# A change to a kernel

A Trainium2 kernel in raw Bass. Each change is traced through the code before it is run; then its result is given, and at the end why.

## The inputs

From the reference program:

~~~python
D_MODEL = 1024
BATCH = 1
SEQ = 256
DEPTH = 4
N_MIXERS = 3
HEAD_DIM = 64
RMS_EPS = 1e-6
NSA_HEADS = 16
NSA_GROUPS = 4
NSA_REP = NSA_HEADS // NSA_GROUPS
NSA_KV = NSA_GROUPS * HEAD_DIM
CMP_BLOCK = 32
CMP_STRIDE = 16
CMP_HIDDEN = 256
SLC_BLOCK = 64
SLC_TOPK = 16
WINDOW = 512
WIN_QBLOCK = 128
NSA_Q_CHUNK = 64
NSA_IN = NSA_HEADS * HEAD_DIM + 6 * NSA_KV + 3 * NSA_HEADS
NSA_SPLITS = [NSA_HEADS * HEAD_DIM + i * NSA_KV for i in range(7)]
MOBA_HEADS = 16
MOBA_BLOCK = 256
MOBA_TOPK = 3
MOBA_Q_CHUNK = 32
CONV_WIDTH = 3
D_FF = -(-8 * D_MODEL // (3 * 256)) * 256
DEPTH_2 = 2
MEM_LEN = 256
N_MIXERS_2 = 2
N_LAYERS_A = (DEPTH_2 + 1) // 2
N_LAYERS_B = DEPTH_2 // 2
MEM_HEADS = 4
MEM_HEAD_DIM = 128
MEM_W = MEM_HEADS * MEM_HEAD_DIM
CHUNK = 128
A_WIDTH = D_MODEL
A_GROUPS = 8
A_GROUP_DIM = A_WIDTH // A_GROUPS
MLA_HEADS = 8
Q_LORA = 512
KV_LORA = 256
NOPE_DIM = 128
ROPE_DIM = 64
V_DIM = 128
QK_DIM = NOPE_DIM + ROPE_DIM
ROPE_BASE = 10000.0
Q_BLOCK = 128
def setup_inputs(seed=0):
    out = dict(first_inputs(seed))
    for name, value in second_inputs(seed + 1).items():
        if name != "x":
            out[name + "_2"] = value
    return out
def setup_inputs(seed=0):
    import zlib
    import numpy as np
    out = dict(_drawn_inputs(seed))
    spreads = {}
    factors = {'mem_norm_g_2': 3.344,
     'mem_qn_g_2': 4.887,
     'mem_kn_g_2': 3.466,
     'a_ln_b_2': 2.711,
     'b_q_norm_g_2': 3.79,
     'b_qn_g_2': 3.256,
     'b_kn_g_2': 5.362,
     'moe_b_group_2': 3.065,
     'moe_b_expert_2': 3.12}
    for name, (base, spread) in spreads.items():
        noise = np.random.default_rng([zlib.crc32(name.encode()), seed]).standard_normal(out[name].shape)
        drawn = base * np.exp(spread * noise) if base else spread * noise
        out[name] = __import__('jax').numpy.asarray(drawn.astype(out[name].dtype))
    for name, factor in factors.items():
        out[name] = (out[name] * factor).astype(out[name].dtype)
    return out
~~~

## The kernel

This version passes the check below. Parts that the changes do not touch are left out, as marked.

~~~python
import math
from contextlib import ExitStack
import concourse.bass as bass
import numpy as np
from concourse import mybir
from concourse.alu_op_type import AluOpType as ALU
F32 = mybir.dt.float32
F32R = mybir.dt.float32r
BF16 = mybir.dt.bfloat16
I32 = mybir.dt.int32
ACT = mybir.ActivationFunctionType
AX = mybir.AxisListType.X
P = 128
T = 2
S = T * P
D = 1024
KD = D // P
PIECE = 2048
RING = 3
LOOKAHEAD = 2
# ... lines 21 to 42 left out
        self.piece = 0
        self.fill = 0
        self.at = 0
# ... lines 46 to 59 left out
        self.job = 0
        self.unit = 0
        self.tables = 0
        self.owed = 0
# ... lines 64 to 78 left out
def build(nc, a, out):
    ctx = ExitStack()
    with ctx:
# ... lines 82 to 85 left out
        bank = [ctx.enter_context(nc.psum_tensor(f"bank{i}", [P, 512], F32)) for i in range(8)]
        raw = sb("raw", [P, RING, PIECE])
        head = sb("head", [P, RING, PIECE], F32R)
# ... lines 89 to 102 left out
        def over_tile(name, shape, at, dt=F32R):
# ... lines 104 to 233 left out
        piece_loaded = [sem(f"piece_loaded{i}") for i in range(RING + 3)]
        head_made = sem("head_made")
        tail_made = sem("tail_made")
        piece_used = sem("piece_used")
        act_z_read = sem("act_z_read")
# ... lines 239 to 246 left out
        rstd_ready = sem("rstd_ready")
# ... lines 248 to 262 left out
        o_ready = sem("o_ready")
# ... lines 264 to 357 left out
        def wait(eng, s, n):
            if not isinstance(n, int) or n > 0:
                eng.wait_ge(s, n)
# ... lines 361 to 365 left out
            return ap.broadcast_to(shape)
        def fills_of(K, gain, first):
# ... lines 368 to 373 stand in the diff
            return fills[slice(*part)] if part else fills
        def walk(e):
            mem_src = lambda t, k: mem[:, t, k * P:(k + 1) * P]
            memory_fill = lambda f: e["prep"](mem_src, KD, G_MEM, "mem", part=(f, f + 1))
# ... lines 378 to 504 left out
            return KD * g + k + 1
# ... lines 506 to 511 stand in the diff
        def probsT_of(u):
# ... lines 513 to 528 left out
        def probT_in(eng, n):
            wait(eng, probT_copied, n + 1)
# ... lines 531 to 541 left out
        def heads_of_64(branch):
            jobs = []
            for n in range(16):
                g = n // NSA_R
                k, side_of = (n // 2, n % 2) if branch is None else (4 * (g // 2) + n % NSA_R, g % 2)
                queries = (q_odd["moba" if branch is None else "nsa"] if side_of else qT)[:, k, :]
                extra = NCMP if branch == 1 else 0
                for t in range(T):
                    nk = (t + 1) * P
                    if branch is None:
                        keys = kT[:, k, 0:nk]
                        at = 2048 + k * P
                    else:
                        keys = key_pairs[:, g // 2, 0:extra + nk] if branch == 1 else kT[:, 12 + g // 2, 0:nk]
                        at = (0, 1792, 2304)[branch] + (g // 2) * P
                    vals = [z[:, kt, at:at + P] for kt in range(t + 1)]
                    jobs.append(dict(scale=None, terms=[(queries[:, t * P:(t + 1) * P], keys)], nk=nk, extra=extra, diag=t, head=n,
                                     v=vals, col=HD * side_of, dv=HD, out=o[:, t, n * HD:(n + 1) * HD],
                                     first=branch != 2,
                                     gate=None if branch is None else gate[:, :, 16 * branch + n]))
            return jobs
# ... lines 563 to 571 left out
        def flips_of_pairs(src, col, dst, n, first=0):
# ... lines 573 to 611 left out
        width_of = []
        raw_slot = []
# ... lines 614 to 630 left out
        nothing = lambda *x, **y: None
# ... lines 632 to 634 left out
        walk(plan | dict(gemm_in=plan_in, gemm_out=lambda w, K, **_: width_of.extend([PIECE] * (K // 2)),
                         glu=lambda units, *x, **_: width_of.extend([PIECE] * (3 * units)),
                         nsa_compress=lambda j: width_of.extend([PIECE] * 4), moe=plan_moe,
                         nsa=lambda j, w, chunk, dst: plan_in(w, 0, KD, [chunk], dst),
                         moba=lambda w, chunk, dst: plan_in(w, 0, KD, [chunk], dst),
                         gmlp=lambda w, chunk, dst: plan_in(w, 0, KD, [chunk], dst),
                         mla=lambda w, chunk, dst, pick: plan_in(w, 8, 2, [chunk], dst)))
        raw_slot.extend(n % RING for n in range(len(raw_slot), len(width_of)))
        raw_turn = [raw_slot[:n + 1].count(raw_slot[n]) for n in range(len(raw_slot))]
        raw_last = [max([m for m in range(n) if raw_slot[m] == raw_slot[n]], default=-1) for n in range(len(raw_slot))]
        def raw_at(n):
            return raw[:, raw_slot[n], :] if raw_slot[n] < RING else raw_extra[raw_slot[n] - RING]
# ... lines 647 to 651 left out
        def _(sp):
# ... lines 653 to 792 left out
            walk(plan | dict(setup=setup, late_setup=late_setup, load_memory=load_memory, gemm_in=gemm_in, gemm_out=gemm_out, glu=glu, nsa_compress=nsa_compress,
                             nsa=lambda j, w, chunk, dst: gemm_in(w, 0, KD, [chunk], dst),
                             moba=lambda w, chunk, dst: gemm_in(w, 0, KD, [chunk], dst),
                             gmlp=lambda w, chunk, dst: gemm_in(w, 0, KD, [chunk], dst),
                             mla=lambda w, chunk, dst, pick: gemm_in(w, 8, 2, [chunk], dst, pick=pick), final_norm=final_norm, moe=moe))
# ... lines 798 to 805 left out
        def _(pe):
# ... lines 807 to 901 left out
            def early_tiles(f, b, ready):
                for s, v in ready:
                    pe.wait_ge(s, v)
                if f == 0:
                    c.split_base = c.split
                    c.single = False
                for q, (k, t) in enumerate([(k, t) for k in (2 * f, 2 * f + 1) for t in range(T)]):
                    ins = nc.tensor.transpose(bank[b][:, q * P:(q + 1) * P], o[:, t, k * P:(k + 1) * P], ident[:, :])
                ins.then_inc(fill_ready, 1)
                c.fill += 1
                c.split += 1
            def out_half(k, t, last, splits, rows=range(2)):
                pe.wait_ge(split_tail, c.split_base + splits)
                pe.wait_ge(tail_made, c.piece + 1)
                s = c.piece % RING
                for kk in rows:
                    for hf in range(2):
                        ins = three(bank[2 * t + hf][:, :], xh[:, k + kk, t * P:(t + 1) * P], xl[:, k + kk, t * P:(t + 1) * P],
                                    lambda r: r[:, s, kk * 1024 + hf * 512:kk * 1024 + hf * 512 + 512], k + kk == 0, False)
                if last:
                    ins.then_inc(piece_used, 1)
                    c.piece += 1
            def out_of(t, last, splits, units=0):
                def run():
                    if units:
                        pe.wait_ge(prob_ready, 2 * (c.job + units))
                    out_half(0, t, last, splits)
                return run
            def gemm_out(w, K, first=0, between=None, begun=None, tiles=None, at={}):
# ... lines 931 to 936 left out
                for k in range(0 if begun is None else 4, K, 2):
# ... lines 938 to 959 left out
                    ins.then_inc(piece_used, 1)
# ... lines 961 to 967 left out
            def glu(units, up, down, loaded=None, ahead=None, between=nothing):
                v0 = c.unit
                def gate_up_piece(k0, slot, first=4):
# ... lines 971 to 977 left out
                    ins.then_inc(piece_used, 1)
# ... lines 979 to 985 left out
                def down_piece(slot, first, final, beside=None):
# ... lines 987 to 1006 left out
                    ins.then_inc(piece_used, 1)
# ... lines 1008 to 1037 left out
                if ahead:
# ... lines 1039 to 1042 left out
                for blocks, dst, m, scale in todo:
                    four(blocks, m, c.flip_reader(act_fill_read, dve_fill_read)[1])
            def flips_copied():
                pe.wait_ge(act_fill_read, c.act_f)
                pe.wait_ge(dve_fill_read, c.dve_f)
            def attend(part, jobs, beside={}):
                flips_copied()
                units = units_of(jobs)
                for i in range(len(units) + 3):
                    if i < len(units):
                        unit, u = units[i], c.job + i
                        s = score_bank(part, u)
                        wait(pe, prob_ready, 2 * (u - 2))
                        for t, (q, (lo, hi)) in enumerate(zip(unit, score_spans(unit))):
                            for m, (lhs, rhs) in enumerate(q["terms"]):
                                ins = nc.tensor.matmul(s[:, lo:hi], lhs, rhs, start=(m == 0), stop=(m == len(q["terms"]) - 1))
                        ins.then_inc(score_ready, 1)
                    if i in beside:
                        beside[i]()
                    if 2 <= i < len(units) + 2:
                        unit, u = units[i - 2], c.job + i - 2
                        pe.wait_ge(prob_ready, 2 * u + 2)
                        probT_in(pe, u - 2)
                        for at in range(0, spans(unit)[1][1], P):
                            ins = nc.tensor.transpose(bank[4 + u % 2][:, at:at + P], probs(u)[:, at:at + P], ident[:, :])
                        ins.then_inc(probT_ready, 1)
                    if i >= 3:
                        unit, u = units[i - 3], c.job + i - 3
                        probT_in(pe, u)
                        wait(pe, o_ready, u)
                        for t, (q, (lo, hi)) in enumerate(zip(unit, spans(unit))):
                            for at in range(lo, hi, P):
                                ins = nc.tensor.matmul(pv_spot(t), probsT_of(u)[:, at:at + P], q["v"][(at - lo) // P],
                                                       start=(at == lo), stop=(at == hi - P))
                        ins.then_inc(pv_ready, 1)
                c.job += len(units)
# ... lines 1079 to 1087 left out
            def nsa_compress(j):
# ... lines 1089 to 1092 left out
                for kind in range(2):
                    for b in range(2):
# ... lines 1095 to 1100 left out
                        ins.then_inc(piece_used, 1)
# ... lines 1102 to 1136 left out
            def nsa(j, w, chunk, dst):
# ... lines 1138 to 1150 left out
                def late_keys():
# ... lines 1152 to 1156 left out
                def probsT(t):
                    def run():
                        pe.wait_ge(cmp_probs, j + 1)
                        for g in range(NSA_G):
                            ins = nc.tensor.transpose(bank[3 - t][:, g * P:(g + 1) * P],
                                                      pc[:, t, g, :, :].rearrange("p r c -> p (r c)"), ident[:, :])
                        ins.then_inc(cmp_probsT, 1)
                    return run
                def output(m):
                    def run():
                        t, f = m // 2, m % 2
                        pe.wait_ge(cmp_probsT_copied, T * (j + 1))
                        if m >= 2:
                            pe.wait_ge(cmp_out_copied, 4 * j + m - 1)
                        for g in (2 * f, 2 * f + 1):
                            ins = nc.tensor.matmul(bank[2 + m % 2][:, (g % 2) * 256:(g % 2) * 256 + 256], pcT[:, t, g, :],
                                                   vbd[:, g, :, :].rearrange("p r d -> p (r d)"), start=True, stop=True)
                        ins.then_inc(cmp_out, 1)
                    return run
                attend("nsa", heads_of_64(1) + heads_of_64(2),
                       {0: first_rows, 1: more_rows((0, 1)), 2: more_rows((2, 3)), 3: chunks_read, 4: late_keys, 15: late_keys_in,
                        21: probsT(0), 23: probsT(1), 25: output(0), 26: output(1), 27: output(2), 28: output(3),
# ... lines 1179 to 1185 stand in the diff
                pe.wait_ge(act_z_read, act_n)
                pe.wait_ge(dve_z_read, dve_n)
                flips(flips_moba()[f])
            def moba(w, chunk, dst):
# ... lines 1190 to 1195 left out
                def values_in():
                    c.chunk_read(False)
                    pe.wait_ge(act_z_read, c.act_z)
                    pe.wait_ge(dve_z_read, c.dve_z)
                attend("moba", heads_of_64(None), {1: values_piece(0, (1, 2, 3)), 2: values_piece(4, range(4)), 8: values_in,
# ... lines 1201 to 1207 stand in the diff
                pass
            def conv_taps(half):
# ... lines 1210 to 1242 left out
            def gmlp(w, chunk, dst):
# ... lines 1244 to 1257 left out
                def mix_last():
                    pe.wait_ge(prob_ready, 2 * (c.job + 4))
# ... lines 1260 to 1282 left out
            def mla(w, chunk, dst, pick):
                def values_in():
# ... lines 1285 to 1290 left out
                flips(flips_mla()[2][6:8])
                chunk_piece(8, 2, 0, chunk[1], (1,))
                pe.wait_ge(act_z_read, c.act_z)
                pe.wait_ge(dve_z_read, c.dve_z)
                attend("mla", heads_of_mla() + scores_of_memory(4),
                       {3: values_in,
                        6: lambda: early_tiles(0, 0, [(o_ready, c.job + 2)]),
# ... lines 1298 to 1304 stand in the diff
                y0 = 8 * i
                def logits(k0):
# ... lines 1307 to 1342 left out
                def gather(g, k0):
# ... lines 1344 to 1348 left out
                    wait(pe, slot_tails, 2 * KD * i + KD * g + k0)
# ... lines 1350 to 1376 left out
                def gate_up_piece(n, half, beside={}):
# ... lines 1378 to 1382 left out
                    for kk in range(4):
# ... lines 1384 to 1388 left out
                        for s in tiles_of(n):
# ... lines 1390 to 1394 left out
                            if kk == 3 and s == tiles_of(n)[-1]:
                                ins.then_inc(piece_used, 1)
# ... lines 1397 to 1453 left out
                def down_piece(n, beside=None):
# ... lines 1455 to 1482 left out
                    ins.then_inc(piece_used, 1)
# ... lines 1484 to 1538 left out
        def _(act):
            c = Tally()
            def make_head(n, width):
                act.wait_ge(piece_loaded[raw_slot[n]], 32 * raw_turn[n])
                wait(act, piece_used, n - RING + 1)
                nc.scalar.activation(head[:, n % RING, 0:width], raw_at(n)[:, 0:width], ACT.Copy).then_inc(head_made, 1)
            def step():
                n = c.piece + LOOKAHEAD
                if n < len(width_of):
                    make_head(n, width_of[n])
                c.piece += 1
            def deferred_step():
# ... lines 1551 to 1556 stand in the diff
            def setup():
                g = rows[:, 0, :]
# ... lines 1559 to 1561 left out
                nc.scalar.activation(gT[:, 0:EARLY], bank[0][:, 0:EARLY], ACT.Copy).then_inc(gains_ready, 1)
                act.wait_ge(gains_ready, 1)
            def late_setup():
                act.wait_ge(gains_banked, 2)
                nc.scalar.activation(gT[:, EARLY:124], bank[7][:, EARLY:124], ACT.Copy)
                nc.scalar.activation(rT[:, 0:88], bank[7][:, 128:216], ACT.Copy).then_inc(gains_ready, 1)
            def last_setup(n):
                act.wait_ge(small_loaded, 16 * 13)
                nc.scalar.activation(wrh, wr[:, :, :, :], ACT.Copy).then_inc(router_heads, 1)
# ... lines 1571 to 1573 left out
            def prep(src, K, gain, source, first=0, part=None):
                if not first and (not part or part[0] == 0):
                    c.at = 0
                if first == 12:
                    act.wait_ge(piece_used, c.piece)
                for k0, n in parts(fills_of(K, gain, first), part):
# ... lines 1580 to 1594 left out
                    if source == "x" and k0 == 1:
                        act.wait_ge(first_loaded, 16)
                        nc.scalar.activation(head[:, 0, 0:1024], raw[:, 0, 0:1024], ACT.Copy).then_inc(first_head, 1)
                if source == "x":
                    act.wait_ge(piece_loaded[0], 32)
                    nc.scalar.activation(head[:, 0, 1024:2048], raw[:, 0, 1024:2048], ACT.Copy).then_inc(head_made, 1)
                    make_head(1, width_of[1])
            def stats(src, width):
                wait(act, h_ready, c.h)
                for t in range(T):
                    n = T * c.norm + t
                    wait(act, squares, n - 1)
                    nc.scalar.activation(junk[:, t, 0:width], src(t), ACT.Square, accum_out=ss[:, n:n + 1]).then_inc(squares, 1)
                c.norm += 1
            def chunk_out(norm, chunk, dst, gelu):
                c0, width = chunk
                act.wait_ge(piece_used, c.piece)
                act.wait_ge(rstd_ready, norm + 1)
                pair = 2 * (c.chunk % 2)
                for t in range(T if gelu else 1):
                    r = T * norm + t
                    y = dst(t, c0, width)
                    nc.scalar.activation(y, as_dst(bank[pair + t][:, 0:width], y), ACT.Gelu if gelu else ACT.Copy, scale=rstd[:, r:r + 1]).then_inc(act_z_read, 1)
# ... lines 1618 to 1633 left out
            def early_heads(f, b):
                def run():
                    act.wait_ge(fill_ready, c.fill + 1)
                    nc.scalar.activation(xh[:, 2 * f:2 * f + 2, :], bank[b][:, :].rearrange("p (k s) -> p k s", k=2), ACT.Copy)\
                        .then_inc(split_head, 1)
                    c.fill += 1
                    c.split += 1
                return run
# ... lines 1642 to 1651 left out
            def glu(units, up, down, loaded=None, ahead=None, between=nothing):
# ... lines 1653 to 1658 left out
                def gated_heads(v, k0=8):
                    for t in range(T):
                        act.wait_ge(gatedT, 2 * v + (t + 1))
                        nc.scalar.activation(xh[:, k0:k0 + 2, t * P:(t + 1) * P],
                                             bank[6 + t][:, 0:2 * P].rearrange("p (j s) -> p j s", j=2),
                                             ACT.Copy).then_inc(gated_head, 1)
                def head_of(u, m):
                    act.wait_ge(piece_loaded[m % RING], 32 * u + 32 * (m // RING + 1))
                    act.wait_ge(piece_used, 3 * u + (m - RING + 1))
                    nc.scalar.activation(head[:, m % RING, :], raw[:, m % RING, :], ACT.Copy).then_inc(head_made, 1)
# ... lines 1669 to 1675 left out
                def unit(u, more):
# ... lines 1677 to 1680 left out
                    act.wait_ge(piece_used, 3 * u + (m + 2))
# ... lines 1682 to 1706 left out
            def attend(part, jobs, beside={}):
                units = units_of(jobs)
                for i in range(len(units) + 3):
                    u = c.job + i - 2
                    if 2 <= i < len(units) + 2:
                        w = spans(units[i - 2])[1][1]
                        act.wait_ge(probT_ready, u + 1)
                        wait(act, pv_ready, u - 1)
                        nc.scalar.activation(probsT_of(u)[:, 0:w], bank[4 + u % 2][:, 0:w], ACT.Copy).then_inc(probT_copied, 1)
                    if i < len(units):
                        unit, u = units[i], c.job + i
                        wait(act, probT_ready, u - 3)
                        for t, ((lo, hi), (at, to)) in enumerate(zip(spans(unit), key_spans(unit))):
                            n = 2 * u + t
                            act.wait_ge(max_ready, 2 * u + 2)
                            if unit[t]["scale"]:
                                act.wait_ge(head_rstd, unit[t]["scale"][2])
                            nc.scalar.activation(probs(u)[:, lo:hi], score_bank(part, u)[:, at:to], ACT.Exp,
                                                 scale=scale_of(unit[t], t) if unit[t]["scale"] else -1.0,
                                                 bias=negmax[:, n % 8:n % 8 + 1], accum_out=total[:, n:n + 1])\
                                .then_inc(prob_ready, 1)
                    if i in beside:
                        beside[i]()
                c.job += len(units)
# ... lines 1731 to 1747 left out
            def nsa_compress(j):
                for _ in range(4):
                    step()
                act.wait_ge(piece_used, c.piece)
                nc.scalar.activation(position_row, bank[7][HD:HD + 1, :], ACT.Copy).then_inc(position_copied, 1)
# ... lines 1753 to 1772 left out
            def nsa_keys_values(j):
                act.wait_ge(cmp_kv, j + 1)
                for r in range(2):
                    b = HD * r
                    nc.scalar.activation(key_pairs[b:b + HD, :, 0:NCMP],
                                         bank[7][b:b + HD, 0:64].rearrange("p (a r c) -> p r a c", r=2, c=NCMP)[:, r], ACT.Copy)
                for r in range(NSA_R):
                    ins = nc.scalar.activation(vbd[:, :, r, :], bank[7][:, 64:320].rearrange("p (g d) -> p g d", g=4),
                                               ACT.Copy, scale=bdmask[:, r:r + 1])
                ins.then_inc(cmp_kv_copied, 1)
            def nsa(j, w, chunk, dst):
                act.wait_ge(act_z_read, c.act_z)
                act.wait_ge(dve_z_read, c.dve_z)
# ... lines 1786 to 1792 stand in the diff
                    act.wait_ge(late_keys_turned, j + 1)
                    nc.scalar.activation(flips_nsa()[2][0][1], bank[2][:, :].rearrange("p (k s) -> p k s", s=S), ACT.Copy)\
                        .then_inc(late_keys_copied, 1)
                def exp():
                    act.wait_ge(cmp_shifted, j + 1)
                    nc.scalar.activation(cs[:, :, :, :], cs[:, :, :, :], ACT.Exp).then_inc(cmp_exp, 1)
                def probsT(t):
                    def run():
                        act.wait_ge(cmp_probsT, T * j + t + 1)
# ... lines 1802 to 1809 stand in the diff
                    act.wait_ge(consts_made, 2)
                flips(flips_moba()[f])
# ... lines 1812 to 1821 stand in the diff
            def conv_taps(half):
                flips(flips_conv()[1][2 * half:2 * half + 2])
            def conv(half):
                flips(flips_conv()[0][2 * half:2 * half + 2])
                for f in range(2 * half, 2 * half + 2):
                    act.wait_ge(conv_acc, f + 1)
                    x = (2 * f + 8) % 12
                    nc.scalar.activation(xh[:, x:x + 2, :], kT[:, 8 + 2 * f:10 + 2 * f, :], ACT.Copy)\
# ... lines 1830 to 1847 left out
            def gmlp(w, chunk, dst):
# ... lines 1849 to 1855 left out
                def values_out():
# ... lines 1857 to 1875 left out
            def mla_queries(f):
# ... lines 1877 to 1882 left out
                for m, (t, n) in enumerate([(t, n) for t in range(T) for n in heads]):
# ... lines 1884 to 1888 left out
            def mla_flips():
                flips(flips_mla()[2])
# ... lines 1891 to 1902 stand in the diff
                n0 = T * (c.norm - 1)
                def slot_heads_of(g, k0):
                    act.wait_ge(slots_gathered, KD * i + KD // 2 * g + k0 // 2 + 1)
                    for k in (k0, k0 + 1):
                        nc.scalar.activation(slots_in(g, k, slot_xh, xh), gather_bank(g, k).rearrange("p (s n) -> p s n", s=2), ACT.Copy,
                                             scale=gN2[:, i, k:k + 1]).then_inc(slot_heads, 1)
                def row_head(t):
                    nc.scalar.activation(row_h[:, t, :, :], h[:, t, :].rearrange("q (p k) -> q k p", k=KD), ACT.Copy)\
                        .then_inc(row_heads, 1)
                def silu(n):
                    act.wait_ge(piece_used, c0 + gate_up_used(n))
# ... lines 1914 to 1918 left out
                def first_silu(t):
                    if t:
                        act.wait_ge(piece_used, c0 + 2)
# ... lines 1922 to 1925 left out
                def first_heads(t):
                    act.wait_ge(gatedT, 2 * v0 + t + 1)
                    nc.scalar.activation(ah[:, :, t * P:(t + 1) * P], bank[6 - t][:, 0:2 * P].rearrange("p (j s) -> p j s", j=2),
                                         ACT.Copy).then_inc(gated_head, 1)
                def gated_heads(n):
# ... lines 1931 to 1934 left out
                    else:
                        b = spot(n, 0)
                        nc.scalar.activation(ah[:, :, b * P:(b + 1) * P],
                                             bank[6 + b][:, 0:2 * P].rearrange("p (j s) -> p j s", j=2),
                                             ACT.Copy).then_inc(gated_head, 1)
                def y_heads(s):
                    last = last_of(s)
                    act.wait_ge(piece_used, c0 + 3 * last + 5 if last < N_EXPERT - 1 else c0 + 3 * N_EXPERT)
                    for hf in range(2):
                        nc.scalar.activation(rows_of(slot_xh, row_h, s)[:, hf * 512:(hf + 1) * 512],
                                             bank[2 * (s % 2) + hf][:, :], ACT.Copy).then_inc(y_head, 1)
                act.wait_ge(router_sums, i + 1)
                nc.scalar.activation(lgT[0:72, :], bank[0][0:72, 0:S], ACT.Copy).then_inc(router_copied, 1)
# ... lines 1948 to 1959 left out
                act.wait_ge(piece_used, c0 + 1)
                act.wait_ge(half_loaded, 32 * (i + 1))
                nc.scalar.activation(half_in(head, c0 + 3, 0), half_of(c0 + 3, 0), ACT.Copy).then_inc(half_head, 1)
                act.wait_ge(piece_loaded[raw_slot[c0 + 3]], 32 * raw_turn[c0 + 3])
                nc.scalar.activation(half_in(head, c0 + 3, 1), half_of(c0 + 3, 1), ACT.Copy).then_inc(head_made, 1)
# ... lines 1965 to 1968 left out
                nc.scalar.activation(cwr[:, :, :, 0, :], cw[:, :, :, :], ACT.Copy).then_inc(weight_heads, 1)
# ... lines 1970 to 2010 left out
        def _(dve):
# ... lines 2012 to 2019 left out
            def make_tail(n, width):
                dve.wait_ge(head_made, n + 1)
# ... lines 2022 to 2024 left out
            def step():
                n = c.piece + LOOKAHEAD
                if n < len(width_of):
                    make_tail(n, width_of[n])
                c.piece += 1
            def deferred_step():
                n = c.piece + LOOKAHEAD - c.owed
                make_tail(n, width_of[n])
                c.owed -= 1
            def quarter_step(q):
                n = c.piece + LOOKAHEAD - c.owed
                s, width = n % RING, width_of[n] // 4
                at = slice(q * width, (q + 1) * width)
                if q == 0:
                    dve.wait_ge(head_made, n + 1)
                ins = nc.vector.tensor_tensor(tail[:, s, at], raw_at(n)[:, at], head[:, s, at].bitcast(F32), ALU.subtract)
                if q == 3:
                    ins.then_inc(tail_made, 1)
                    c.owed -= 1
# ... lines 2044 to 2082 left out
            def prep(src, K, gain, source, first=0, part=None):
                if not first and (not part or part[0] == 0):
                    c.at = 0
                for k0, n in parts(fills_of(K, gain, first), part):
# ... lines 2087 to 2101 left out
                    c.split += 1
                    if source == "x" and k0 == 1:
# ... lines 2104 to 2109 stand in the diff
                                            ALU.subtract).then_inc(tail_made, 1)
                    make_tail(1, width_of[1])
            def stats(src, width):
                n = T * c.norm
                dve.wait_ge(squares, n + T)
                nc.vector.tensor_scalar(var[:, n:n + T], ss[:, n:n + T], 1.0 / width, EPS, ALU.mult, ALU.add)\
                    .then_inc(variance, 1)
                c.norm += 1
            def chunk_out(norm, chunk, dst):
                c0, width = chunk
                r = T * norm + 1
                dve.wait_ge(piece_used, c.piece)
                dve.wait_ge(rstd_ready, norm + 1)
                y = dst(1, c0, width)
                nc.vector.tensor_scalar(y, as_dst(bank[2 * (c.chunk % 2) + 1][:, 0:width], y), rstd[:, r:r + 1], None, ALU.mult).then_inc(dve_z_read, 1)
                c.chunk_read(False)
            def gemm_in(w, k0, K, chunks, dst, gelu=False, back=1, defer=False, between=None, pick=None, at={}):
                kp = min(K, 4)
                for c0, width in chunks:
# ... lines 2129 to 2141 left out
                    else:
                        chunk_out(c.norm - back, (c0, width), dst)
            def add_residual(ahead=None):
                if ahead:
# ... lines 2146 to 2153 stand in the diff
                    else:
# ... lines 2155 to 2160 stand in the diff
                        ahead(3)
                        ahead(4)
                c.h += 4
            def early_tails(f, b):
                def run():
                    dve.wait_ge(split_head, c.split + 1)
                    nc.vector.tensor_tensor(xl[:, 2 * f:2 * f + 2, :], bank[b][:, :].rearrange("p (k s) -> p k s", k=2),
                                            xh[:, 2 * f:2 * f + 2, :].bitcast(F32), ALU.subtract).then_inc(split_tail, 1)
                    c.fill += 1
                    c.split += 1
                return run
# ... lines 2172 to 2182 left out
            def glu(units, up, down, loaded=None, ahead=None, between=nothing):
# ... lines 2184 to 2198 left out
                def tail_of(u, m):
                    dve.wait_ge(head_made, 3 * u + (m + 1))
# ... lines 2201 to 2239 left out
            def attend(part, jobs, beside={}):
                units = units_of(jobs)
                for i in range(len(units) + 3):
# ... lines 2243 to 2252 left out
                            count(nc.vector.tensor_tensor(cs[:, :, unit[0]["head"], :], causal_cmp[:, :, :], score_bank(part, u)[:, 0:2 * w]
                                                          .rearrange("p (t x) -> p t x", t=T)[:, :, 0:NCMP], ALU.subtract))
# ... lines 2255 to 2275 left out
                    if i >= 3:
# ... lines 2277 to 2286 left out
                        ins.then_inc(o_ready, 1)
# ... lines 2288 to 2339 left out
            def nsa(j, w, chunk, dst):
                c.piece += 2
                c.owed += 2
                def values_out():
                    chunk_out(c.norm - 1, chunk, dst)
                def gates():
# ... lines 2346 to 2352 stand in the diff
                    last()
                    link(nc.vector.tensor_reduce(cm[:, :, :], cs[:, :, :, :], AX, ALU.max))
                    count(nc.vector.tensor_scalar(cm[:, :, :], cm[:, :, :], LOWEST, None, ALU.max))
                def shift():
# ... lines 2357 to 2376 left out
                def output(m):
                    def run():
                        t, f = m // 2, m % 2
                        dve.wait_ge(cmp_out, 4 * j + m + 1)
                        dve.wait_ge(o_ready, c.job + output_at[m] - 3)
                        x = o[:, t, 512 * f:512 * (f + 1)]
                        nc.vector.tensor_tensor(x, x, bank[2 + m % 2][:, :], ALU.add).then_inc(cmp_out_copied, 1)
                        dve.wait_ge(cmp_out_copied, 4 * j + m + 1)
                    return run
                output_at = (26, 27, 28, 29)
                def sum_and_inverse():
                    row_sum()
                    inverse()
                def gated_probs():
# ... lines 2391 to 2407 stand in the diff
                dve.wait_ge(dve_z_read, c.dve_z)
                x, u = (z[:, :, at + 512 * half:at + 512 * half + 512] for at in (D, 2 * D))
# ... lines 2410 to 2550 left out
            def mla(w, chunk, dst, pick):
                c.piece += 1
                c.owed += 1
# ... lines 2554 to 2561 stand in the diff
                n0 = T * (c.norm - 1)
                b4, b8, b44 = [P, T, N_GROUP], [P, T, PER_GROUP], [P, N_GROUP, N_GROUP]
# ... lines 2564 to 2713 left out
                def ranked_tail(hf):
                    if hf:
                        dve.wait_ge(head_made, c0 + 4)
# ... lines 2717 to 2752 left out
                def add_whole(t):
                    dve.wait_ge(piece_used, c0 + 3 * (WHOLE - 1) + 5)
# ... lines 2755 to 2793 left out
                for n in range(2, N_EXPERT):
# ... lines 2795 to 2815 left out
                    if c0 + 3 * n + 3 < len(width_of):
                        make_tail(c0 + 3 * n + 3, width_of[c0 + 3 * n + 3])
# ... lines 2818 to 2820 left out
                c.owed = 1 - i
                y_tails(3)
# ... lines 2823 to 2829 stand in the diff
                        dve.wait_ge(output_ready, c.outputs)
                        x = h[:, t, hf * 512:(hf + 1) * 512]
# ... lines 2832 to 2842 left out
        def _(pool):
# ... lines 2844 to 2979 left out
            def mla(w, chunk, dst, pick):
# ... lines 2981 to 2994 left out
            walk(plan | dict(setup=setup, stats=stats, gemm_in=gemm_in, gemm_out=residual, glu=residual, final_norm=final_norm, moe=moe,
                             norm_memory_keys=norm_memory_keys, memory_keys=memory_keys, nsa_queries=lambda j: count_flips(4), nsa_last_queries=lambda j: count_flips(1),
                             nsa_hidden=nsa_hidden, moba_flips=lambda f: count_flips(4),
                             nsa=lambda j, w, chunk, dst: c.chunk_read(False), moba=lambda w, chunk, dst: c.chunk_read(False), conv_taps=lambda half: count_flips(2), conv=lambda half: count_flips(2),
# ... lines 2999 to 3012 left out
~~~

## The check

Each version is built for the chip and then run in the instruction-level simulator with its race detector on. The run must end, and the outputs must be finite and agree with the reference within bounds. A version can fail by a data race, a semaphore race, a deadlock, NaN or inf, wrong values, a read of memory that it has not written, or a refusal by the build. The simulator fills memory that was never written with NaN and refuses most reads of bytes that still belong to an earlier tile. The race detector takes semaphore waits and drains, with what follows from them, as order. Queue order serves between TensorE's matmuls and transposes, except in the row-tile case below; on another engine it does not order a compute instruction's write after an earlier compute instruction's read, whatever the distance. It also counts as data races, when nothing orders them, two engines on one PSUM bank and 32-partition quadrant, reads included; two matmuls from different row tiles of one tiling mode into one bank and quadrant; and two Pool instructions in which different Q7 cores both read or both write the same 16 partitions, the cores being counted from each operand's start partition. A wait on an engine's compute instruction covers its earlier compute instructions. Most reads of SBUF or PSUM bytes last written under another tensor's name are refused, padding included.

## Change 1, to the kernel above

~~~diff
--- before.py
+++ after.py
@@ -368,6 +368,14 @@
             if K == KD and gain is not None and not first:
                 return (0, 1), (1, 1), (2, 2), (4, 2), (6, 2)
             return tuple((k, 2) for k in range(0, K, 2))
+        def together(*plans):
+            at = {}
+            for plan_of in plans:
+                for i, f in plan_of.items():
+                    at[i] = (lambda g, f: lambda: (g(), f()))(at[i], f) if i in at else f
+            return at
+        def quarters(first, step):
+            return {first + q: lambda q=q: step(q) for q in range(4)}
         def sum_order(ahead):
             return [(t, hf) for t in range(T) for hf in range(2)] if ahead else [(t, hf) for hf in range(2) for t in range(T)]
         def parts(fills, part):
@@ -506,6 +514,11 @@
         def acc(t, hf):
             return bank[(4, 0)[hf] + t]
         def score_bank(part, u):
+            i = u % 48 if part == "nsa" else u - 84 if part == "mla" else 0
+            if part == "nsa" and i >= 7:
+                return bank[3] if i == 7 else bank[(7, 0, 1)[(i - 1) % 3]]
+            if part == "mla" and i >= 3:
+                return bank[i - 3] if i < 5 else bank[(7, 2, 3)[(i - 2) % 3]]
             return bank[{"nsa": (7, 0, 1), "moba": (0, 1, 7), "mla": (7, 2, 3), "gmlp": (3, 2, 7)}[part][u % 3]]
         def probs(u):
             return prob_slots[u % 4 // 2][:, 512 * (u % 2):512 * (u % 2) + 512]
@@ -1179,7 +1192,7 @@
                         29: lambda: early_tiles(0, 2, [(o_ready, c.job + 20), (cmp_out_copied, 4 * j + 3)]),
                         30: lambda: early_tiles(1, 3, [(o_ready, c.job + 24), (cmp_out_copied, 4 * j + 4)]),
                         31: lambda: early_tiles(2, 2, [(o_ready, c.job + 28), (split_tail, c.split_base + 1)]),
-                        32: out_of(0, False, 1, 32), 33: out_of(1, True, 3), 34: lambda: out_half(2, 1, False, 2, (0,))})
+                        32: out_of(0, False, 1, 31), 33: out_of(1, True, 3), 34: lambda: out_half(2, 1, False, 2, (0,))})
                 out_half(2, 1, False, 2, (1,))
             def moba_flips(f):
                 act_n, dve_n = c.chunk_free[c.chunk - (1 if f else 2)]
@@ -1201,7 +1214,7 @@
                                                    12: lambda: early_tiles(0, 2, [(o_ready, c.job + 4)]),
                                                    13: lambda: early_tiles(1, 3, [(o_ready, c.job + 8)]),
                                                    15: lambda: early_tiles(2, 2, [(o_ready, c.job + 12), (split_tail, c.split_base + 1)]),
-                                                   16: out_of(0, False, 1, 16), 17: out_of(1, True, 3),
+                                                   16: out_of(0, False, 1, 15), 17: out_of(1, True, 3),
                                                    18: lambda: out_half(2, 1, False, 2, (0,))})
                 out_half(2, 1, False, 2, (1,))
             def conv_product(half):
@@ -1298,7 +1311,7 @@
                         8: lambda: early_tiles(1, 1, [(o_ready, c.job + 4)]),
                         10: lambda: early_tiles(2, 0, [(o_ready, c.job + 6), (split_tail, c.split_base + 1)]),
                         11: lambda: early_tiles(3, 1, [(o_ready, c.job + 8), (split_tail, c.split_base + 2)]),
-                        12: out_of(1, False, 1, 12), 13: out_of(0, True, 4), 14: lambda: out_half(2, 0, False, 2, (0,))})
+                        12: out_of(1, False, 1, 11), 13: out_of(0, True, 4), 14: lambda: out_half(2, 0, False, 2, (0,))})
                 out_half(2, 0, False, 2, (1,))
             def moe(i):
                 v0, c0 = c.unit, c.piece
@@ -1551,6 +1564,17 @@
                 n = c.piece + LOOKAHEAD - c.owed
                 make_head(n, width_of[n])
                 c.owed -= 1
+            def quarter_step(q):
+                n = c.piece + LOOKAHEAD - c.owed
+                width = width_of[n] // 4
+                at = slice(q * width, (q + 1) * width)
+                if q == 0:
+                    act.wait_ge(piece_loaded[raw_slot[n]], 32 * raw_turn[n])
+                    wait(act, piece_used, n - RING + 1)
+                ins = nc.scalar.activation(head[:, n % RING, at], raw_at(n)[:, at], ACT.Copy)
+                if q == 3:
+                    ins.then_inc(head_made, 1)
+                    c.owed -= 1
             def load_table(func):
                 nc.scalar.activation(table[:, c.tables:c.tables + 1], half[:, 0:1], func)
                 c.tables += 1
@@ -1786,7 +1810,6 @@
                 nc.scalar.activation(gate[:, :, :], z[:, :, 2560:2608], ACT.Exp, scale=-1.0).then_inc(gate_exp, 1)
                 c.piece += 2
                 c.owed += 2
-                deferred_step()
                 def values_out():
                     chunk_out(c.norm - 1, chunk, dst, False)
                 def late_keys():
@@ -1802,8 +1825,10 @@
                         nc.scalar.activation(pcT[:, t, :, :], bank[3 - t][:, :].rearrange("p (g s) -> p g s", g=4), ACT.Copy)\
                             .then_inc(cmp_probsT_copied, 1)
                     return run
-                attend("nsa", heads_of_64(1) + heads_of_64(2), {0: deferred_step, 2: values_out, 5: late_keys, 18: exp, 22: probsT(0), 24: probsT(1),
-                        29: early_heads(0, 2), 30: early_heads(1, 3), 31: early_heads(2, 2)})
+                attend("nsa", heads_of_64(1) + heads_of_64(2),
+                       together({2: values_out, 5: late_keys, 18: exp, 22: probsT(0), 24: probsT(1),
+                                 29: early_heads(0, 2), 30: early_heads(1, 3), 31: early_heads(2, 2)},
+                                quarters(3, quarter_step), quarters(7, quarter_step)))
                 step()
             def moba_flips(f):
                 if f == 0:
@@ -1812,10 +1837,13 @@
                 if f == 0:
                     load_table(ACT.Exp)
             def moba(w, chunk, dst):
+                c.piece += 2
+                c.owed += 2
                 def values_out():
                     chunk_out(c.norm - 1, chunk, dst, False)
-                attend("moba", heads_of_64(None), {1: step, 2: step, 3: values_out,
-                                                   12: early_heads(0, 2), 13: early_heads(1, 3), 15: early_heads(2, 2)})
+                attend("moba", heads_of_64(None),
+                       together({3: values_out, 12: early_heads(0, 2), 13: early_heads(1, 3), 15: early_heads(2, 2)},
+                                quarters(0, quarter_step), quarters(4, quarter_step)))
                 step()
             def conv_product(half):
                 pass
@@ -1891,12 +1919,11 @@
             def mla(w, chunk, dst, pick):
                 c.piece += 1
                 c.owed += 1
-                deferred_step()
                 def values_out():
                     chunk_out(c.norm - 2, chunk, dst, False)
                 attend("mla", heads_of_mla() + scores_of_memory(4),
-                       {1: values_out, 6: early_heads(0, 0), 8: early_heads(1, 1), 10: early_heads(2, 0), 11: early_heads(3, 1),
-                        12: deferred_step})
+                       together({1: values_out, 6: early_heads(0, 0), 8: early_heads(1, 1), 10: early_heads(2, 0), 11: early_heads(3, 1),
+                                 12: deferred_step}, quarters(1, quarter_step)))
                 step()
             def moe(i):
                 v0, c0 = c.unit, c.piece
@@ -2104,6 +2131,8 @@
                         dve.wait_ge(first_head, 1)
                         nc.vector.tensor_tensor(tail[:, 0, 0:1024], raw[:, 0, 0:1024], head[:, 0, 0:1024].bitcast(F32), ALU.subtract)\
                             .then_inc(first_tail, 1)
+                if source == "h" and c.owed:
+                    quarter_step(3)
                 if source == "x":
                     dve.wait_ge(head_made, 1)
                     nc.vector.tensor_tensor(tail[:, 0, 1024:2048], raw[:, 0, 1024:2048], head[:, 0, 1024:2048].bitcast(F32),
@@ -2146,8 +2175,6 @@
                     ahead(0)
                     ahead(1)
                 for n, (t, hf) in enumerate(sum_order(ahead)):
-                    if not ahead:
-                        quarter_step(n)
                     if n < 3:
                         c.outputs += 1
                         dve.wait_ge(output_ready, c.outputs)
@@ -2155,6 +2182,8 @@
                         dve.wait_ge(piece_used, c.piece)
                     x = h[:, t, hf * 512:(hf + 1) * 512]
                     nc.vector.tensor_tensor(x, x, bank[2 * t + hf][:, :], ALU.add).then_inc(h_ready, 1)
+                    if not ahead and n < 3:
+                        quarter_step(n)
                     if ahead and n == 0:
                         ahead(2)
                     if ahead and n == 1:
@@ -2346,7 +2375,6 @@
                     dve.wait_ge(gate_exp, j + 1)
                     link(nc.vector.tensor_scalar(gate[:, :, :], gate[:, :, :], 1.0, None, ALU.add))
                     link(nc.vector.reciprocal(gate[:, :, :], gate[:, :, :]))
-                    deferred_step()
                 def last():
                     dve.wait_ge(dve_step, steps[0])
                 def row_max():
@@ -2391,17 +2419,21 @@
                     gated()
                     probs_out()
                 attend("nsa", heads_of_64(1) + heads_of_64(2),
-                       {0: gates, 1: deferred_step, 2: values_out, 16: row_max, 17: shift, 19: sum_and_inverse, 20: gated_probs}
-                       | {i: output(m) for m, i in enumerate(output_at)}
-                       | {30: early_tails(0, 2), 31: early_tails(1, 3), 32: early_tails(2, 2)})
+                       together({0: gates, 2: values_out, 16: row_max, 17: shift, 19: sum_and_inverse, 20: gated_probs},
+                                {i: output(m) for m, i in enumerate(output_at)},
+                                {30: early_tails(0, 2), 31: early_tails(1, 3), 32: early_tails(2, 2)},
+                                quarters(8, quarter_step), quarters(12, quarter_step)))
                 step()
             def moba_flips(f):
                 flips(flips_moba()[f])
             def moba(w, chunk, dst):
+                c.piece += 2
+                c.owed += 2
                 def values_out():
                     chunk_out(c.norm - 1, chunk, dst)
-                attend("moba", heads_of_64(None), {1: step, 2: step, 3: values_out,
-                                                   13: early_tails(0, 2), 14: early_tails(1, 3), 16: early_tails(2, 2)})
+                attend("moba", heads_of_64(None),
+                       together({3: values_out, 13: early_tails(0, 2), 14: early_tails(1, 3), 16: early_tails(2, 2)},
+                                quarters(5, quarter_step), quarters(9, quarter_step)))
                 step()
             def conv_product(half):
                 dve.wait_ge(act_z_read, c.act_z)
@@ -2554,8 +2586,8 @@
                 def values_out():
                     chunk_out(c.norm - 2, chunk, dst)
                 attend("mla", heads_of_mla() + scores_of_memory(4),
-                       {0: deferred_step, 1: values_out, 7: early_tails(0, 0), 9: early_tails(1, 1), 11: early_tails(2, 0),
-                        12: early_tails(3, 1), 13: deferred_step})
+                       together({1: values_out, 7: early_tails(0, 0), 9: early_tails(1, 1), 11: early_tails(2, 0),
+                                 12: early_tails(3, 1), 13: deferred_step}, quarters(6, quarter_step)))
                 step()
             def moe(i):
                 v0, c0 = c.unit, c.piece
@@ -2823,7 +2855,7 @@
                 c.unit += 18
                 for hf in range(2):
                     if c.owed and hf:
-                        for q in range(4):
+                        for q in range(3):
                             quarter_step(q)
                     for t in range(T):
                         c.outputs += 1
~~~

### Trace

1. Hunks in order.
- `together` merges beside plans (both callables at a shared step, left then right). `quarters(first, step)` gives four steps.
- `score_bank` gets new bank choices for nsa (from i = 7) and mla (from i = 3).
- PE `out_of` thresholds: nsa 32 to 31, moba 16 to 15, mla 12 to 11 (`prob_ready`).
- ACT gains `quarter_step` (writes `head`, waits `piece_loaded` and `piece_used`, increments `head_made`).
- ACT nsa, moba and mla replace whole head casts by quarters.
- DVE `prep` with source "h" does quarter 3. `add_residual` does quarters 0 to 2 after its adds.
- DVE nsa, moba and mla replace whole tails by quarters.
- DVE `moe` end does three quarters, not four.

2. `together`: does the lambda capture late? `(lambda g, f: lambda: (g(), f()))(at[i], f)` binds both by argument, and `quarters` binds `q=q`. The merge closes there. At a shared index the older action goes first.

3. Numbering of units. `heads_of_64` makes 16 heads x 2 tiles. The old thresholds 32, 16 and 12 give nsa 32 units, moba 16 and mla 12. With two nsa passes, one moba, and gmlp's four units (`2 * (c.job + 4)`), the starts are nsa 0 and 48, moba 32, gmlp 80, mla 84. `u % 48` and `u - 84` agree with this.

4. nsa banks by hand.
- i = 0..6 use 7,0,1,7,0,1,7. i = 7 uses bank 3. i = 8, 9, 10 use 0, 1, 7, and i = 29, 30, 31 use 0, 1, 7.
- Reuse of 0 at i = 8 follows i = 4, 1 at 9 follows 5, and 7 at 10 follows 6. These gaps of 4 are covered by `wait(pe, prob_ready, 2 * (u - 2))`, which covers units through u - 3.
- `out_of(0, ..., 31)` writes banks 0 and 1 and waits for units 0..30. The last reader of bank 1 is unit 30, so 31 is enough. Unit 31 is in bank 7.

5. Is bank 3 free at nsa step 7? Step 3 is `chunks_read` on PE, four steps earlier. Its body is left out; its name and the chunk banks suggest it waits for the chunk reads. The next visible writer is `probsT(0)` on `bank[3 - t]` at step 21, where the score wait covers units through 18, unit 7 included. Nothing printed fails.

6. moba banks are unchanged, since `i` is 0 for it: `(0, 1, 7)[u % 3]` with u = 32..47. Unit 47 is at 47 % 3 = 2, bank 7, while 45 and 46 are in banks 0 and 1. Threshold 15 covers units through 46, which is right for banks 0 and 1.

7. mla banks by hand.
- i = 0, 1, 2 use 7, 2, 3. i = 3 uses bank 0 and i = 4 bank 1. i = 5..11 use 7,2,3,7,2,3,7.
- `out_of(1, False, 1, 11)` writes banks 2 and 3. The last score use of bank 3 is i = 10, so 11 closes that.
- Banks 0 and 1 are newly used. Who else is in them when units 3 and 4 are written?

8. Where does mla's value chunk lie? `chunk_out` on ACT reads `bank[pair + t]` for t = 0, with `pair = 2 * (c.chunk % 2)`, so it is bank 0 or 2. DVE reads `bank[pair + 1]`.
- PE fills the chunk with `chunk_piece(8, 2, 0, chunk[1], (1,))` before `attend`. Unit 1's scores go to bank 2 at step 1, with only `prob_ready` of units through 82 waited for, while ACT's `values_out` comes as beside step 1, after unit 1's Exp.
- A pair of 2 would therefore have been overwritten in the version that passes. The chunk is in banks 0 and 1. `early_tiles(0, 0, ...)` reusing bank 0 only at step 6, after `values_in` at 3, fits this.

9. Is ACT's read of bank 0 ordered before PE's unit 3 write into it? PE in `attend` at i = 3, u = 87:
- `wait(pe, prob_ready, 2 * (u - 2))` is 170, which means unit 84's two Exps.
- Then the matmuls go into `score_bank` = bank 0.
- Only afterwards does `if i in beside: beside[i]()` run `values_in`.

ACT: i = 0 does Exp of unit 84. i = 1 does Exp of unit 85, which brings `prob_ready` to 172, and only then `values_out`, whose Copy reads bank 0 and increments `act_z_read`. The value 170 is met before that Copy is issued.

10. Could another wait on PE cover it?
- At i = 2 the transposes wait `prob_ready, 2 * u + 2` with u = 84, again 170, and `probT_in(pe, 82)`, which is older.
- The waits before `attend`, `act_z_read` at `c.act_z`, cannot include this chunk: ACT reaches its `values_out` only after Exps of units 84 and 85, whose scores PE issues inside `attend`. Waiting for it there would hang the passing code.
- The body of `values_in` is left out, but whatever it waits for comes after unit 3's matmuls in PE's stream. No order exists.

11. Consequence. PE can write bank 0 while ACT is still in Exp of unit 85 or reading the chunk. All partitions are used, so a PE write and an ACT read meet on one bank and quadrant. The Trainium skill's PSUM page says the hardware does not arbitrate such a pair and that banks must be guarded by semaphore. The chunk's values could also be overwritten before they are read. Bank 1 at i = 4 is after `values_in`, so its DVE read may be covered; that body is unseen.

12. Piece accounting in nsa. Let p be the first value piece. After `c.piece += 2; c.owed += 2`, n = p + 2, then p + 3. ACT casts at steps 3..6 and 7..10, waiting for `piece_used` p and p + 1. PE uses those pieces in its first steps and next needs n at step 32. DVE tails at 8..11 and 12..15 wait for `head_made` at q = 0. No cycle appears.

13. moba: ACT at 0..3 and 4..7, DVE at 5..8 and 9..12, PE's use at 16. mla: ACT at 1..4, DVE at 6..9, PE at 12. Both are in time. Only q = 3 increments `head_made`, and ACT's earlier quarters are covered by a wait on it. A quarter's start of 512 fp32 elements is aligned.

14. DVE's deferred quarter: `add_residual` does n = 0, 1, 2 and `prep` with "h" does 3, which decrements `owed`. `moe` does q = 0..2 and leaves `owed` set for the next `prep`. The `walk` order is left out; no fault is visible.

15. Weighing. The unordered bank 0 pair in mla exists on every schedule, since it rests on missing order and not on timing. Wrong values could follow from the same fault, but the detector meets the pair first. Forecast: a data race between PE's score matmuls of unit 87 and ACT's value-chunk Copy.

Verdict before the run: it fails with a data race (chance of passing: 6 in 100).

### Result

The version failed with a data race.

~~~text
PsumBankConflict: PSUM bank conflict (core 0): Activation READ(bank0) and the earlier PE WRITE(bank0) both use PSUM bank 0, partitions 0-31, and nothing orders them: the earlier instruction is PE instruction #8600 and engine Activation is only synchronized with PE instructions through #8590.
Prior Instruction I-10712 :  PE Matmult out=[dt.float32@bank0_set+128:[[512, 128], [1, 256]]] in=[dt.float32@kT_set+768:[[4096, 128], [1, 256]], dt.float32@qT_set+896:[[2048, 128], [1, 128]]] start_tensor_calc=True stop_tensor_calc=False tile_size=(128, 128) tile_position=(0, 0) 
Current Instruction I-15304 : ACT Activation wait:S[rstd_ready]>=14 out=[dt.float32@side_set+1536:[[4096, 128], [1, 512]]] in=[dt.float32@bank0_set:[[512, 128], [1, 512]], 0, dt.float32@rstd_set+26:[[64, 128], [1, 1]], 0] func=ActivationFunctionType.Copy  update:S[act_z_read]++1
~~~

## Trying a fix

Step 9 found this: PE #8600 is unit 87's second-tile score matmul in bank 0, and ACT's chunk Copy, synchronized through #8590, is unordered with it. `values_in`, likely holding both chunk-read waits, must precede unit 3's scores; delaying bank 0 instead would collide with `early_tiles(0, 0)`.

~~~diff
--- before.py
+++ after.py
@@ -1307,5 +1307,5 @@
                 pe.wait_ge(dve_z_read, c.dve_z)
                 attend("mla", heads_of_mla() + scores_of_memory(4),
-                       {3: values_in,
+                       {2: values_in,
                         6: lambda: early_tiles(0, 0, [(o_ready, c.job + 2)]),
                         8: lambda: early_tiles(1, 1, [(o_ready, c.job + 4)]),
~~~

With `values_in` at step 2, PE passes the chunk-read waits before unit 87 writes bank 0 and unit 88 writes bank 1. ACT and DVE reach `values_out` at step 1 with scores already issued, so no cycle appears. At step 6 `prob_ready` covers unit 87 before bank 0 is reused. The left-out body might need something later, and the deferred quarters may hide a second fault, but a pass is more likely. Chance of passing: 77 in 100.

The patched version passed the check.

The pass confirms that `values_in` holds a wait covering the Copy, which the try could only call likely; that body stays left out. The patched version was not run on a chip. It cures the fault by real order. It also orders a little more than the fault needs: unit 84's transposes, which follow `beside[2]`, now wait for the chunk reads too. The bank 3 choice and the quarter hunks were not tested alone.

## Why change 1 failed

The deciding rule, from the Trainium skill's PSUM page, is that two engines on one bank and quadrant need an order between them. Before the change, mla scores kept to banks 7, 2 and 3, so no score matmul wrote bank 0 between `values_out` and `early_tiles(0, 0, ...)` at step 6, which stood after `values_in`. A chip is harmed too (not run): the page reports wrong data on colliding reads, and unread chunk values could be overwritten.

The trace in hindsight. The cause was reached. Steps 9 and 10 decided it, and their numbers hold when recounted, as do the banks in steps 4, 6 and 7.

Step 8 inferred that the chunk lies in banks 0 and 1; the message's read of bank 0 confirms its ACT half. Step 5's bank 3 rested on the name `chunks_read`, and steps 10, 11 and 14 touched left-out bodies. The patched version's pass leaves the bank 3 choice, the quarter accounting and bank 1's guard without a reported fault in the simulator.

To carry over. When a rotation of PSUM banks takes in a bank that another engine still reads, find the wait that covers that read, directly or through other waits, and check that it stands before the first new write in the writer's own stream, not in a callback run after it.
